# A change to a kernel

A Trainium2 kernel in raw Bass. Each change is traced through the code before it is run; then its result is given, and at the end why.

## The inputs

From the reference program:

~~~python
D_MODEL = 2048
BATCH = 1
SEQ = 256
DEPTH = 2
MIX_WIDTH = D_MODEL
A_HEAD_DIM = 64
A_WIDTH = 3 * D_MODEL // 8
A_Q_HEADS = A_WIDTH // A_HEAD_DIM
A_KV_HEADS = A_Q_HEADS // 3
A_GROUP = A_Q_HEADS // A_KV_HEADS
A_KV_WIDTH = A_KV_HEADS * A_HEAD_DIM
WINDOW = 128
ATTN_BLOCK = 128
ROPE_THETA = 500000.0
ROT_DIM = A_HEAD_DIM // 4
B_WIDTH = D_MODEL // 4
B_CONV_WIDTH = 31
C_HEAD_DIM = 128
C_HEADS = (MIX_WIDTH - A_WIDTH - B_WIDTH) // C_HEAD_DIM
C_WIDTH = C_HEADS * C_HEAD_DIM
C_CONV_WIDTH = 4
CHUNK = 64
EPS = 1e-6
MAX_POS_OFFSET = 4096
COL_SPLITS = (A_WIDTH, A_KV_WIDTH, A_KV_WIDTH, A_WIDTH,
              2 * B_WIDTH, B_WIDTH,
              3 * C_WIDTH, C_HEADS, C_HEADS, C_WIDTH)
IN_COLS = sum(COL_SPLITS)
EXPAND = 2
D_INNER = EXPAND * D_MODEL
PLE_DIM = 256
N_MIXERS = 2
POOL_WINDOWS = (2, 4, 8, 16)
N_POOL_GROUPS = len(POOL_WINDOWS)
POOL_GROUP_DIM = D_INNER // N_POOL_GROUPS
LRU_HEADS = 16
LRU_BLOCK = D_INNER // LRU_HEADS
CONV_WIDTH = 4
def setup_inputs(seed=0):
    out = dict(first_inputs(seed))
    for name, value in second_inputs(seed + 1).items():
        if name != "x":
            out[name + "_2"] = value
    return out
def setup_inputs(seed=0):
    import zlib
    import numpy as np
    out = dict(_drawn_inputs(seed))
    spreads = {}
    factors = {'norm_w': 2.894,
     'q_norm_w': 8.0,
     'k_norm_w': 8.0,
     'sinks': 18.051,
     'b_conv_b': 5.075,
     'b_ln_w': 8.0,
     'b_ln_b': 8.0,
     'b_pw_b': 6.482,
     'c_onorm_w': 5.056,
     'conv_b_2': 26.952,
     'lru_ba_2': 194.001,
     'lru_bx_2': 64.0,
     'g_ple_in_2': 32.84,
     'g_pre_2': 6.934,
     'g_post_2': 8.0,
     'pool_b_2': 8.0,
     'pool_scale_2': 8.0,
     'lru_wa_2': 4.732,
     'g_ple_out_2': 8.0}
    for name, (base, spread) in spreads.items():
        noise = np.random.default_rng([zlib.crc32(name.encode()), seed]).standard_normal(out[name].shape)
        drawn = base * np.exp(spread * noise) if base else spread * noise
        out[name] = __import__('jax').numpy.asarray(drawn.astype(out[name].dtype))
    for name, factor in factors.items():
        out[name] = (out[name] * factor).astype(out[name].dtype)
    return out
~~~

## The kernel

This version passes the check below. Parts that the changes do not touch are left out, as marked.

~~~python
import numpy as np
import concourse.bass as bass
from concourse import mybir
from contextlib import ExitStack
F32 = mybir.dt.float32
F32R = mybir.dt.float32r
I32 = mybir.dt.int32
ALU = mybir.AluOpType
ACT = mybir.ActivationFunctionType
AX = mybir.AxisListType
T = 256
NRAW = 3
NSPL = 3
SPLIT = ("w_in", "w_out", "w_in_2", "w_out_2", "w_ple_gate_2", "pool_w_2")
SLOT = 2048
LNEXP = "natural_log_exp_and_others"
SEMS = ("head", "tab", "pos", "x0", "x1", "x2", "x3", "w0", "w1", "w2", "saved", "back", "gpost", "gple", "pT", "out",
        "chunk", "half", "norm_p", "dn_p", "cf_p", "at_p",
        "hi", "ev_a", "norm_a", "dn_a", "cf_a", "at_a", "y_a", "u_a", "step_a", "post_a",
        "lo", "ev_v", "norm_v", "dn_v", "cf_v", "at_v", "y_v", "x_v", "uc_v", "d_v", "z_v", "step_v", "post_v")
def plan():
    ch = []
    def cols(name, l, c0, n, nkt=16, step=4):
# ... lines 24 to 35 stand in the diff
        cols("w_in", l, 1280, 512)
        cols("w_in", l, 1792, 256, step=8)
        late = ((6, 4), (10, 4), (14, 2))
        soon = ((0, 4), (4, 2))
        for part, gs in ((late, (0, 1)), (soon, (0, 1)), (late + soon, (2,)), (late + soon, (3,))):
            for g in gs:
                for k, n in part:
                    ch.append(("w_out", l, k, n, 512 * g, 512))
    def u(l, g, i):
        cols("w_in_2", l, 1024 * g + 512 * i, 512)
    def z(l, g, i):
        cols("w_in_2", l, 4096 + 1024 * g + 512 * i, 512)
    def o(l, g):
        for i in range(4):
            for k in (0, 4):
                ch.append(("w_out_2", l, 8 * g + k, 4, 512 * i, 512))
    def pool(g):
        for i in range(2):
            for k in (0, 4):
                ch.append(("pool_w_2", g, k, 4, 512 * i, 512))
    def gates(n):
        ch.append(("lru_w", 0, 8 * n, 8, 0, 256))
    def post(l):
        for g in range(2):
            ch.append(("w_ple_2", l, 0, 2, 1024 * g, 1024))
        for g in range(4):
            cols("w_ple_gate_2", l, 512 * g, 512)
# ... lines 63 to 119 left out
def table_order():
    first = ["ident", "eps", "norm_w"]
# ... lines 122 to 129 left out
class Signals:
    def __init__(self, nc, ctx):
        self.sem = {n: ctx.enter_context(nc.semaphore("s_" + n)) for n in SEMS}
        self.count = {}
        self.at = {}
        self.bank = {}
# ... lines 136 to 142 left out
    def to(self, name, *key):
        return self.sem[name], self.at[name, key] if self.final else 1
# ... lines 145 to 152 left out
class Waits:
    def __init__(self, e):
        self.e, self.seen = e, {}
    def wait_ge(self, sem, value):
        if self.seen.get(id(sem), 0) < value:
            self.seen[id(sem)] = value
# ... lines 159 to 173 stand in the diff
    chunks = plan()
    NCH = len(chunks)
    AT, NT = column_table()
    split_at = [c for c in range(NCH) if chunks[c][0] in SPLIT]
    split_no = {c: s for s, c in enumerate(split_at)}
    ctx = ExitStack()
    with ctx:
        TB = ctx.enter_context(nc.sbuf_tensor("TB", [128, NT], F32))
        SM = ctx.enter_context(nc.sbuf_tensor("SM", [128, 1056], F32))
        POSI = ctx.enter_context(nc.sbuf_tensor("POSI", [128, 8], I32))
        W = ctx.enter_context(nc.sbuf_tensor("W", [128, NRAW, SLOT], F32))
        WH = ctx.enter_context(nc.sbuf_tensor("WH", [128, NSPL, SLOT], F32R))
# ... lines 186 to 191 stand in the diff
        def over(name, off, shape, dt=F32):
            return nc.alloc_sbuf_tensor_at(name, shape, dt, offset=q_at + 4 * off)
        X = over("X", 10240, [128, 2, 2048])
        Y = over("Y", 0, [128, 16, 256])
# ... lines 196 to 201 left out
        PS = ctx.enter_context(nc.psum_tensor("PS", [128, 4096], F32))
        K = Signals(nc, ctx)
        up, to = K.up, K.to
        def tb(name, off=0, n=1):
            return TB[:, AT[name] + off:AT[name] + off + n]
        def tbl(name, n=128):
            return TB[:, AT[name]:AT[name] + n]
        def row(name, l):
            w = SHAPE[name][1]
            return TB[:, AT[name] + l * w:AT[name] + (l + 1) * w]
        def sc(off, n):
            assert off + n <= NQ - 4096, (off, n)
            return Q[:, 4096 + off:4096 + off + n]
        def quad(ap):
            return ap.rearrange("p (u c) -> p u c", u=4)
        def pair(ap):
            return ap.rearrange("p (a c) -> p a c", a=2)
        def bank(g, b):
            return PS[:, 1024 * (g % 2) + 512 * b:1024 * (g % 2) + 512 * b + 512]
        def sbank(*key):
            i = K.bank.get(key, 0)
# ... lines 223 to 225 left out
        DIAG = pair(SM[:, 704:960])
# ... lines 227 to 230 left out
        RAW = sc(0, 18 * 259).rearrange("p (i c) -> p i c", i=18)
        CT = sc(4662, 4608).rearrange("p (i c) -> p i c", i=18)
        CQ, CK, CV = sc(4662, 1536), sc(4662 + 1536, 1536), sc(4662 + 3072, 1536)
        o0 = 4662 + 4608
        KB, EG, DS, DI, KD = (sc(o0 + 1536 * k, 1536) for k in range(5))
        SS, VN = CK, KB[:, 0:768]
        UU, TT_, XX = sc(0, 1536), sc(1536, 1536), sc(3072, 1536)
# ... lines 238 to 244 stand in the diff
        GP, GL, JUNK = Q[:, 8192:10240], Q[:, 18432:20480], Q[:, 20480:20992]
        PT = Q[:, 21760:22272].rearrange("p (k t) -> p k t", k=2)
        ZT = Q[:, 8192:10240].rearrange("p (i c) -> p i c", i=8)
        PU, PA, PB = (Q[:, 18432 + 1088 * k:19520 + 1088 * k].rearrange("p (i c) -> p i c", i=4) for k in range(3))
        RAWL = Q[:, 14336:15372].rearrange("p (i c) -> p i c", i=4)
        UCS = (Q[:, 15372:16396], Q[:, 20512:21536])
        ucs = [v.rearrange("p (i c) -> p i c", i=4) for v in UCS]
# ... lines 252 to 261 left out
        for c, (name, l, k0, nk, c0, n) in enumerate(chunks):
            if name == "w_in" and c0 == 1792:
# ... lines 264 to 270 left out
        def sync(e, w):
            K_slot = [0]
            xv_d = xin.rearrange("(t p) c -> p t c", t=2)
            e.dma_start(TB[:, 0:NH], tab[:, 0:NH]).then_inc(*up("head", by=16))
# ... lines 275 to 278 left out
            for c, (name, l, k0, nk, c0, n) in enumerate(chunks):
                if c == NRAW:
                    e.dma_start(TB[:, NH:], tab[:, NH:]).then_inc(*up("tab", by=16))
# ... lines 282 to 292 left out
            for g in range(4):
                w.wait_ge(*to("x_v", "end", 1, g))
# ... lines 295 to 297 left out
        def gpsimd(e, w):
# ... lines 299 to 316 left out
            w.wait_ge(*to("y_v", "pool", 3, 1))
# ... lines 318 to 320 left out
            w.wait_ge(*to("y_v", "lru", 7, 1))
            pre_post(1)
        def tensor(e, w):
            begin, pump, finish = sides_of()
# ... lines 325 to 336 left out
            class Group:
# ... lines 338 to 342 left out
                def feed(self, kts=None, col=0, half=None):
# ... lines 344 to 357 left out
                    for kl, kt in enumerate(kts):
# ... lines 359 to 362 left out
                        for n_p, (wt, s) in enumerate(passes):
                            first = self.done == 0 and n_p == 0
                            last = self.done == self.nk - 1 and n_p == len(passes) - 1
                            end = kl == nk - 1 and n_p == len(passes) - 1
# ... lines 367 to 397 left out
            def proj(n, ncols, mode="cm"):
                Group(from_h, lambda kt: [("norm_v", n, "hl", kt)], ncols, mode, 16).all()
# ... lines 400 to 409 left out
            def delta_net(l):
# ... lines 411 to 495 left out
                for c in range(4):
# ... lines 497 to 501 left out
                    w.wait_ge(*to("dn_a", l, "wk", 2))
# ... lines 503 to 520 left out
                    for h in range(6):
                        cs = slice(256 * h + 64 * c, 256 * h + 64 * c + 64)
# ... lines 523 to 528 left out
                    yield
                yield
                w.wait_ge(*to("dn_a", l, "oo"))
                for k in range(3):
# ... lines 533 to 539 stand in the diff
                for m in range(4):
                    i = mm(b[:, 0:256], ones, ACC[:, m, :], start=(m == 0), stop=(m == 3))
                i.then_inc(*up("cf_p", l, "mu"))
                yield
                b = side(("cf", l, "var"), ("cf_a", l, "ln"))
                w.wait_ge(*to("cf_a", l, "sq"))
                for m in range(4):
                    i = mm(b[:, 0:256], ones, CFT[:, 256 * m:256 * m + 256], start=(m == 0), stop=(m == 3))
                i.then_inc(*up("cf_p", l, "var"))
                yield
            def attention(l):
                q4 = QK.rearrange("p (t n d) -> p t n d", t=2, n=16)
                kr = KR.rearrange("p (t n r d) -> p t n r d", t=2, n=4, r=2)
                qt = QT.rearrange("p (i t) -> p i t", i=6)
                kt2 = KT2.rearrange("p (i t) -> p i t", i=4)
# ... lines 555 to 596 left out
                av = AV.rearrange("p (t d) -> p t d", t=2)
# ... lines 598 to 600 left out
                for n in range(3):
                    b = side(("at", l, "av", n), ("at_v", l, "av", n))
                    for j in range(2):
                        for q in range(2):
                            h = 4 * n + 2 * j + q
                            o = b[64 * q:64 * q + 64, 256 * j:256 * j + 256]
                            vs = slice(64 * (h // 3), 64 * (h // 3) + 64)
                            mm(o[:, 0:128], av[:, 0, vs], s3[:, h, 0:128], start=(j == 0))
                            mm(o[:, 128:256], av[:, 0, vs], s3[:, h, 128:256], start=False, stop=False)
                            i = mm(o[:, 128:256], av[:, 1, vs], s3[:, h, 256:384], start=False)
# ... lines 611 to 628 stand in the diff
                proj(l, 512)
                proj(l, 256)
                def mk():
                    return Group(from_h, lambda kt: [("y_v", l, kt - kt % 2)], 512, "tm", 16)
                ga, gb = mk(), mk()
                for g in (ga, gb):
                    for _ in range(3):
                        g.feed()
                finish(att)
# ... lines 638 to 641 left out
            def out_part(l, g, halves=1):
                if l == 0:
                    def ready(kt):
                        return [("y_v", "pool", g, (kt - 8 * g) // 4)]
                else:
                    def ready(kt):
                        n = 2 * g + (kt - 8 * g) // 4
                        return [("y_v", "lru", n, (kt % 4) // 2 if n == 7 else 0)]
# ... lines 650 to 653 left out
            def pool_layer():
                def load_u(g):
                    proj(2, 512)
                    proj(2, 512)
# ... lines 658 to 669 left out
            def lru_layer():
                def gates(n):
                    c = here["c"]
                    ucv = ucs[n % 2]
# ... lines 674 to 722 left out
        def scalar(e, w):
            begin, pump, finish = sides_of()
            here = {"c": 0, "g": 0, "end": None}
            def act(o, a, f, *sig, **k):
                if here["end"]:
                    w.wait_ge(*here["end"])
                sig = sig or ("step_a",)
                e.activation(o, a, f, **k).then_inc(*up(*sig))
                here["end"] = (K.sem[sig[0]], K.count[sig[0]])
            def lnexp():
                e.preload_act_table_set(LNEXP)
            def high(c):
# ... lines 735 to 740 left out
                e.activation(WH[:, s % NSPL, 0:m], W[:, c % NRAW, 0:m], ACT.Copy).then_inc(*up("hi", c))
# ... lines 742 to 747 left out
            def group(n):
                for _ in range(n):
                    tick()
                here["g"] += 1
                w.wait_ge(*to("chunk", here["c"] - 1))
                return here["g"] - 1
# ... lines 754 to 775 left out
            def taps(l, i, n):
# ... lines 777 to 781 left out
            def delta_net(l, g4):
# ... lines 783 to 802 left out
                for k in range(6):
                    w.wait_ge(*to("dn_p", l, "ss", k))
                    act(rn[:, 512 * k:512 * k + 512], sbank("dn", l, "ss", k), ACT.Ln, "dn_a", l, "ln", k,
                        scale=1.0, bias=tb("eps"))
                act(rn, rn, ACT.Exp, "dn_a", l, "rn", scale=-0.5, bias=0.0)
# ... lines 808 to 810 left out
                for k in range(3):
                    w.wait_ge(*to("dn_p", l, "tu", k))
                    act(TT_[:, 512 * k:512 * k + 512], sbank("dn", l, "tu", k), ACT.Copy, "dn_a", l, "tu", k)
# ... lines 814 to 816 left out
                for _ in range(10):
                    yield
                for k in range(3):
                    for which, dst in (("uv", U2), ("wk", WT)):
                        w.wait_ge(*to("dn_p", l, which, k))
                        act(dst[:, 512 * k:512 * k + 512], sbank("dn", l, which, k), ACT.Copy, "dn_a", l, which, k)
                yield
                for c in range(4):
                    yield
                    w.wait_ge(*to("dn_p", l, "o", c))
                    act(OC.rearrange("p (h t) -> p h t", h=6)[:, :, 64 * c:64 * c + 64],
                        sbank("dn", l, "o", c)[:, 0:384].rearrange("p (h t) -> p h t", h=6), ACT.Copy,
# ... lines 829 to 834 left out
                for k in range(3):
                    w.wait_ge(*to("dn_p", l, "on", k))
                    act(KD[:, 512 * k:512 * k + 512], sbank("dn", l, "on", k), ACT.Ln, "dn_a", l, "on", k,
# ... lines 838 to 844 stand in the diff
                yield
                rs = CFT[:, 0:256]
                lnexp()
                w.wait_ge(*to("cf_p", l, "var"))
                act(rs, sbank("cf", l, "var")[:, 0:256], ACT.Ln, "cf_a", l, "ln", scale=1.0 / 512, bias=tb("eps"))
                act(rs, rs, ACT.Exp, "cf_a", l, "rs", scale=-0.5, bias=0.0)
                w.wait_ge(*to("cf_v", l, "nrm"))
                for m in range(4):
                    act(ACC[:, m, :], ACC[:, m, :], ACT.Silu, *(("cf_a", l, "silu") if m == 3 else ()),
                        scale=tb("b_ln_w", 4 * l + m), bias=tb("b_ln_b", 4 * l + m))
                yield
            def attention(l):
# ... lines 857 to 859 left out
                act(SQ, QK, ACT.Square, "at_a", l, "sq")
                lnexp()
                w.wait_ge(*to("at_v", l, "ss"))
                act(sm[:, 0:32], sm[:, 0:32], ACT.Ln, scale=1.0 / 64, bias=tb("eps"))
                act(sm[:, 0:32], sm[:, 0:32], ACT.Exp, "at_a", l, "rs", scale=-0.5, bias=0.0)
# ... lines 865 to 867 left out
                for k in range(5):
                    dst = QT[:, 512 * k:512 * k + 512] if k < 3 else KT2[:, 512 * (k - 3):512 * (k - 3) + 512]
                    w.wait_ge(*to("at_p", l, "qt", k))
                    act(dst, sbank("at", l, "qt", k), ACT.Copy, "at_a", l, "qt", k)
                yield
                def scores(q):
                    hs = slice(4 * q, 4 * q + 4)
                    w.wait_ge(*to("at_v", l, "mx", q))
                    for h in range(4 * q, 4 * q + 4):
                        for b_, (c0, c1) in enumerate(((0, 128), (128, 384))):
                            k = 12 * b_ + h
                            act(p3[:, h, c0:c1], s3[:, h, c0:c1], ACT.Exp, bias=sm[:, 56 + k:57 + k], scale=1.0,
                                accum_out=sm[:, 80 + k:81 + k])
                    act(es[:, :, hs], es[:, :, hs], ACT.Exp, "at_a", l, "es", q, scale=1.0, bias=0.0)
                def turned(q):
                    for n in range(3 * q, 3 * q + 3):
                        if n % 2:
                            w.wait_ge(*to("at_p", l, "turn", n))
                            act(AS[:, 512 * n:512 * n + 512], sbank("at", l, "turn", n), ACT.Copy,
# ... lines 887 to 896 left out
                turned(2)
                yield
                yield
# ... lines 900 to 905 stand in the diff
                        act(RAW[:, 4 * i + 2 * b:4 * i + 2 * b + 2, 3:259], pair(bank(g, b)), ACT.Copy,
# ... lines 907 to 933 stand in the diff
                    for t in range(2):
                        act(qv[:, t, 512 * i:512 * i + 512], bank(g, t), ACT.Copy, *(("ev_a", g) if t else ()))
# ... lines 936 to 941 stand in the diff
                for n, t0 in ((4, 0), (2, 4)):
                    g = group(n)
                    for b in range(n // 2):
                        act(Y[:, t0 + 2 * b:t0 + 2 * b + 2, :], pair(bank(g, b)), ACT.Silu,
                            *(("ev_a", g) if b == n // 2 - 1 else ()))
                def ysplit(k, *ready):
                    w.wait_ge(*to(*ready))
                    act(HH[:, k:k + 2, :], Y[:, k:k + 2, :], ACT.Copy, "y_a", l, k)
# ... lines 950 to 953 left out
                for _ in range(6):
                    tick()
                finish(att)
                for k in (0, 2, 4):
                    ysplit(k, "at_v", l, "av", k // 2)
                for _ in range(4):
# ... lines 960 to 963 left out
                for i in (2, 3):
                    g = group(5)
                    sumsq(1 + l, i, SQX, X, ("ev_v", g))
            def out_part(l, g, halves=1):
                for hf in range(halves):
                    for i in range(4):
                        gi = group(2 // halves)
# ... lines 971 to 976 left out
            def pool_layer():
# ... lines 978 to 986 left out
                def load_u(g):
                    for i in range(2):
                        gi = group(4)
                        if (g, i) != (0, 0):
                            finish(here["win"])
                            w.wait_ge(*to("d_v", *((g, 0) if i else (g - 1, 1))))
                        for b in range(2):
                            act(PU[:, 2 * b:2 * b + 2, 16:272], pair(bank(gi, b)), ACT.Copy,
                                *(("ev_a", gi) if b else ()))
                        here["win"] = begin(windows(g, i))
                mix_end = {}
                load_u(0)
                for g in range(4):
                    for i in range(2):
                        gi = group(4)
                        if g:
                            w.wait_ge(*to("y_v", "pool", g - 1, 1))
                        for b in range(2):
                            act(ZT[:, 4 * i + 2 * b:4 * i + 2 * b + 2, :], pair(bank(gi, b)), ACT.Silu,
                                *(("ev_a", gi) if b else ()))
# ... lines 1007 to 1009 left out
                    finish(here["win"])
                    for i in range(2):
                        gi = group(2)
                        w.wait_ge(*to("ev_v", gi))
                        if g:
                            w.wait_ge(*to("chunk", oend))
                        act(YH[:, 4 * i:4 * i + 4, :], ZT[:, 4 * i:4 * i + 4, :], ACT.Copy, "y_a", "pool", g, i)
                    mix_end[g] = here["c"] - 1
                    if g < 3:
# ... lines 1019 to 1029 stand in the diff
                        if k:
                            w.wait_ge(*to("chunk", gate_chunk[n]))
                        else:
                            w.wait_ge(*to("half", "gate", n))
                        for j in range(4):
# ... lines 1035 to 1041 stand in the diff
                        act(R[:, c_], R[:, c_], ACT.Exp, scale=1.0, bias=0.0)
                        act(SQ2[:, c_], R[:, c_], ACT.Square, "step_a", "sq", n, k)
                    yield
                    for k, c_ in enumerate(cut):
                        w.wait_ge(*to("step_v", "ta", n, k))
                        act(TA[:, c_], TA[:, c_], ACT.Sqrt, "step_a", "rt", n, k)
                    yield
                    for k in range(parts):
                        j0 = 4 * (n % 2) + m * k
                        w.wait_ge(*to("z_v", n, k))
                        if n > 1 and k == 0 and n // 2 > 0:
                            w.wait_ge(*to("chunk", o_end[n // 2 - 1]))
                        act(YH[:, j0:j0 + m, :], ZT[:, j0:j0 + m, :], ACT.Copy, "y_a", "lru", n, k)
                    yield
# ... lines 1056 to 1059 left out
                act(e_, e_, ACT.Exp, "step_a", "c8", scale=-1.0, bias=0.0)
                gate_chunk, o_end = {}, {}
                def load_u(n):
                    gi = group(4)
# ... lines 1064 to 1067 left out
                    for b in range(2):
                        act(RAWL[:, 2 * b:2 * b + 2, 3:259], pair(bank(gi, b)), ACT.Copy, *(("ev_a", gi) if b else ()))
                load_u(0)
                ch = None
                for n in range(8):
                    gi = group(4)
                    if n > 1:
                        w.wait_ge(*to("y_v", "lru", n - 2, 0))
                    for b in range(2):
                        t0 = 4 * (n % 2) + 2 * b
                        act(ZT[:, t0:t0 + 2, :], pair(bank(gi, b)), ACT.Silu, *(("ev_a", gi) if b else ()))
                    if n < 7:
                        load_u(n + 1)
                    if n % 2 == 0 and n > 0:
                        finish(ch)
                        out_part(1, n // 2 - 1)
                        o_end[n // 2 - 1] = here["c"] - 1
                    if ch:
                        finish(ch)
# ... lines 1087 to 1092 stand in the diff
            def post(l, n):
                rstd(3 + 4 * l, SM[:, 12:14])
                for i in range(4):
                    tick(again=i in (0, 2))
                    gi = here["g"]
# ... lines 1098 to 1102 left out
                    if i == 0:
                        w.wait_ge(*(to("y_v", "pool", 3, 1) if l == 0 else to("y_v", "lru", 7, 1)))
                    for t in range(2):
                        act(E[:, t, 512 * i:512 * i + 512], bank(gi, t), ACT.Copy, *(("ev_a", gi) if t else ()))
# ... lines 1107 to 1110 left out
                for i in range(4):
                    gi = group(4)
                    cs = slice(512 * i, 512 * i + 512)
                    for t in range(2):
                        act(O[:, t, cs], bank(gi, t), ACT.Sigmoid, *(("ev_a", gi) if t else ("post_a", "sg", l, i)))
# ... lines 1116 to 1147 left out
        def vector(e, w):
            begin, pump, finish = sides_of()
            here = {"c": 0, "g": 0, "end": None}
            def before():
                if here["end"]:
                    w.wait_ge(*here["end"])
# ... lines 1154 to 1158 left out
            def tt(o, a, b, op, *sig):
                before()
                e.tensor_tensor(o, a, b, op).then_inc(*after(sig))
            def stt(o, a, s, b, op0, op1, *sig):
                before()
                e.scalar_tensor_tensor(out=o, in0=a, scalar=s, in1=b, op0=op0, op1=op1).then_inc(*after(sig))
            def ts(o, a, s1, s2, op0, op1, *sig):
                before()
                if s2 is None:
                    e.tensor_scalar(o, a, s1, None, op0).then_inc(*after(sig))
                else:
                    e.tensor_scalar(o, a, s1, s2, op0, op1).then_inc(*after(sig))
# ... lines 1171 to 1179 left out
            def zero(o, *sig):
                before()
                e.memset(o, 0.0).then_inc(*after(sig))
# ... lines 1183 to 1195 left out
            def group(n):
                for _ in range(n):
                    tick()
                here["g"] += 1
                w.wait_ge(*to("chunk", here["c"] - 1))
                return here["g"] - 1
# ... lines 1202 to 1253 left out
            def taps(l, i, n, g):
                wo = AT["c_conv_w"] + 72 * l
                w.wait_ge(*to("ev_a", g))
                for k in range(4):
                    for m in range(n):
                        wk = TB[:, wo + 18 * k + 4 * i + m:wo + 18 * k + 4 * i + m + 1]
                        end = ("dn_v", l, "tap", i) if k == 3 and m == n - 1 else ()
# ... lines 1261 to 1266 left out
            def delta_net(l, zc):
# ... lines 1268 to 1345 left out
                zero(SS[:, 0:768], "dn_v", l, "s", 0)
# ... lines 1347 to 1349 left out
                for c in range(4):
# ... lines 1351 to 1360 left out
                    if c < 3:
                        for h in range(6):
                            w.wait_ge(*to("dn_p", l, "kv", c, h // 4))
                            stt(S2[:, 128 * h:128 * h + 128], S[:, 128 * h:128 * h + 128],
                                EG4[:, h, 64 * c + 63:64 * c + 64],
                                sbank("dn", l, "kv", c, h // 4)[:, 128 * (h % 4):128 * (h % 4) + 128],
                                ALU.mult, ALU.add, *(("dn_v", l, "s", c + 1) if h == 5 else ()))
# ... lines 1368 to 1370 left out
                stt(OC, OC, TB[:, AT["c_onorm_w"] + l:AT["c_onorm_w"] + l + 1], KD, ALU.mult, ALU.mult)
                yc = Y[:, 10:16, :].rearrange("p i c -> p (i c)")
                w.wait_ge(*to("ev_a", zc))
# ... lines 1374 to 1389 stand in the diff
                yield
                w.wait_ge(*to("cf_a", l, "rs"))
                tt(ACC, ACC, CFT[:, 0:256].unsqueeze(1).to_broadcast([128, 4, 256]), ALU.mult, "cf_v", l, "nrm")
                yield
            def attention(l):
                qk3 = QK.rearrange("p (n d) -> p n d", d=64)
                w.wait_ge(*to("at_a", l, "sq"))
                reduce(sm[:, 0:32], SQ.rearrange("p (n d) -> p n d", d=64), ALU.add, "at_v", l, "ss")
# ... lines 1398 to 1405 left out
                q4 = QK.rearrange("p (t n d) -> p t n d", t=2, n=16)
# ... lines 1407 to 1416 left out
                tt(x2, r4[2], r4[3], ALU.add)
                kr = KR.rearrange("p (t n r d) -> p t n r d", t=2, n=4, r=2)
# ... lines 1419 to 1426 left out
                parts = ((0, 128), (128, 384))
# ... lines 1428 to 1439 left out
                def weights(q):
                    hs = slice(4 * q, 4 * q + 4)
                    w.wait_ge(*to("at_a", l, "es", q))
                    tt(den[:, :, hs], den[:, :, hs], es[:, :, hs], ALU.add)
                    recip(den[:, :, hs], den[:, :, hs])
                    for b_, (c0, c1) in enumerate(parts):
# ... lines 1446 to 1468 left out
                for n in range(3):
                    ya = Y[:, 2 * n:2 * n + 2, :].rearrange("p i c -> p (i c)")
                    w.wait_ge(*to("at_p", l, "av", n))
                    w.wait_ge(*to("ev_a", 20 * l + 15))
# ... lines 1473 to 1478 stand in the diff
                    g = group(4)
                    if i == 4:
                        src = pair(bank(g, 1)[:, 0:32])
                        for k in range(2):
                            copy(gs[:, 120 + 12 * k:132 + 12 * k].rearrange("p (h t) -> p h t", h=6),
# ... lines 1484 to 1505 stand in the diff
                w.wait_ge(*to("ev_a", g - 4))
                for m in range(4):
                    stt(Y[:, 6 + m, :], bank(g, m // 2)[:, 256 * (m % 2):256 * (m % 2) + 256],
                        tb("b_pw_b", 4 * l + m), Y[:, 6 + m, :], ALU.add, ALU.mult, *(("ev_v", g) if m == 3 else ()))
                group(4)
                group(2)
                def ysplit(k):
                    w.wait_ge(*to("y_a", l, k))
                    tt(HL[:, k:k + 2, :], Y[:, k:k + 2, :], HH[:, k:k + 2, :].bitcast(F32), ALU.subtract, "y_v", l, k)
                def add_x(i, g):
                    w.wait_ge(*to("back", l))
                    for t in range(2):
                        v = X[:, t, 512 * i:512 * i + 512]
                        tt(v, v, bank(g, t), ALU.add, *(("ev_v", g) if t else ()))
                for k in (6, 8, 10, 12, 14):
                    ysplit(k)
                for _ in range(6):
                    tick()
                finish(att)
                for k in (0, 2, 4):
                    ysplit(k)
                for _ in range(4):
# ... lines 1528 to 1532 left out
                for i in (2, 3):
                    add_x(i, group(5))
            def out_part(l, g, halves=1):
                for hf in range(halves):
                    for i in range(4):
                        gi = group(2 // halves)
# ... lines 1539 to 1547 left out
            def pool_layer():
                def windows(g, i, gi):
                    w.wait_ge(*to("ev_a", gi))
# ... lines 1551 to 1570 left out
                def load_u(g):
                    for i in range(2):
                        gi = group(4)
# ... lines 1574 to 1580 left out
                for g in range(4):
                    for i in range(2):
                        gi = group(4)
                    w.wait_ge(*to("ev_a", gi))
# ... lines 1585 to 1589 left out
                    for i in range(2):
                        gi = group(2)
# ... lines 1592 to 1597 left out
                        tt(YL[:, 4 * i:4 * i + 4, :], ZT[:, 4 * i:4 * i + 4, :],
                           YH[:, 4 * i:4 * i + 4, :].bitcast(F32), ALU.subtract, "y_v", "pool", g, i)
# ... lines 1600 to 1602 left out
            def lru_layer():
                wo = AT["conv_w_2"]
                def conv(n, g):
                    ucv = ucs[n % 2]
                    w.wait_ge(*to("ev_a", g))
                    if n > 1:
                        w.wait_ge(*to("chunk", gate_chunk[n - 2]))
                    for k in range(4):
                        for m in range(4):
                            i = 4 * n + m
                            wk = TB[:, wo + 32 * k + i:wo + 32 * k + i + 1]
                            if k == 0:
                                ts(ucv[:, m, :], RAWL[:, m, 0:256], wk, tb("conv_b_2", i), ALU.mult, ALU.add)
                            else:
                                stt(ucv[:, m, :], RAWL[:, m, k:k + 256], wk, ucv[:, m, :], ALU.mult, ALU.add,
                                    *(("uc_v", n) if k == 3 and m == 3 else ()))
                def chain(n, gi, zg):
                    parts = 2 if n == 7 else 1
                    m = 4 // parts
                    cut = [slice(256 * m * k, 256 * m * (k + 1)) for k in range(parts)]
                    UC = UCS[n % 2]
                    v3 = lambda ap: ap.rearrange("p (i c) -> p i c", i=m)
                    w.wait_ge(*to("ev_a", gi))
                    for k, c_ in enumerate(cut):
# ... lines 1627 to 1633 stand in the diff
                    for k, c_ in enumerate(cut):
                        w.wait_ge(*to("step_a", "sq", n, k))
                        stt(TA[:, c_], SQ2[:, c_], 1.0, TA[:, c_], ALU.add, ALU.mult)
                        ts(TA[:, c_], TA[:, c_], 0.0, None, ALU.max, None, "step_v", "ta", n, k)
                    yield
                    j0 = 4 * (n % 2)
                    for k, c_ in enumerate(cut):
                        w.wait_ge(*to("step_a", "rt", n, k))
                        tt(IG[:, c_], IG[:, c_], TA[:, c_], ALU.mult)
                        for j in range(m * k, m * (k + 1)):
                            js = slice(256 * j, 256 * j + 256)
                            before()
                            e.tensor_tensor_scan(TA[:, js], R[:, js], IG[:, js], 0.0, ALU.mult, ALU.add).then_inc(
                                *after(()))
                        zv = ZT[:, j0 + m * k:j0 + m * (k + 1), :]
                        w.wait_ge(*to("ev_a", zg))
                        tt(zv, zv, v3(TA[:, c_]), ALU.mult, "z_v", n, k)
                    for k in range(parts):
                        js = slice(j0 + m * k, j0 + m * (k + 1))
                        w.wait_ge(*to("y_a", "lru", n, k))
                        tt(YL[:, js, :], ZT[:, js, :], YH[:, js, :].bitcast(F32), ALU.subtract, "y_v", "lru", n, k)
                    yield
                w.wait_ge(*to("norm_v", 4, "hl", 15))
                ts(ng, TB[:, AT["lru_L_2"]:AT["lru_L_2"] + 32], -1.0, None, ALU.mult, None, "step_v", "ng")
                softplus(c8, ng, SM[:, 960:1056], 32, "step_a", "c8")
                ts(c8, c8, -8.0, None, ALU.mult, None)
                zero(RAWL[:, :, 0:3], "step_v", "raw0")
                gate_chunk = {}
                conv(0, group(4))
# ... lines 1663 to 1680 left out
            def post(l, n):
# ... lines 1682 to 1694 left out
                for i in range(4):
                    g = group(4)
                    cs = slice(512 * i, 512 * i + 512)
                    for t in range(2):
                        w.wait_ge(*(to("ev_a", g) if t else to("post_a", "sg", l, i)))
# ... lines 1700 to 1728 left out
        for f, _ in engines:
# ... lines 1730 to 1733 left out
        def _(e):
            sync(e, Waits(e))
        @block.gpsimd
        def _(e):
            gpsimd(e, Waits(e))
        @block.tensor
        def _(e):
            tensor(e, Waits(e))
        @block.vector
        def _(e):
            vector(e, Waits(e))
        @block.scalar
        def _(e):
            scalar(e, Waits(e))
def kernel(**inputs):
    import concourse.bacc as bacc
# ... lines 1750 to 1755 left out
    total = sum(128 * nk * n for _, _, _, nk, _, n in ch)
# ... lines 1757 to 1763 left out
    cols = []
    for name in table_order():
        if name in const:
            cols.append(const[name])
        elif name in CHAN:
            cols.append(arr[name].reshape(-1, 128).T)
        else:
            cols.append(np.broadcast_to(arr[name].reshape(1, -1), (128, arr[name].size)))
    tab = np.ascontiguousarray(np.concatenate(cols, axis=1))
    pT = np.ascontiguousarray(arr["p_2"][:, 0].reshape(2, 256, 2, 128).transpose(3, 0, 2, 1).reshape(128, 1024))
    arrays = {
        "wall": wall, "tab": tab, "pT": pT,
        "pos": np.ascontiguousarray(arr["positions"].reshape(2, 128).T),
# ... lines 1777 to 1783 stand in the diff
    xsave = nc.dram_tensor("xsave", (256, 2048), F32, kind="Internal").ap()
    program(nc, d["wall"], d["tab"], d["pos"], d["pT"], d["x"], d["g_post"], d["g_ple_out"], xsave, out)
    r = run(nc, [{"in_" + n: a for n, a in arrays.items()}], core_ids=[0])
    return r.results[0]["out_0"].reshape(1, 256, 2048)
~~~

## The check

Each version is built for the chip and then run in the instruction-level simulator with its race detector on. The run must end, and the outputs must be finite and agree with the reference within bounds. A version can fail by a data race, a semaphore race, a deadlock, NaN or inf, wrong values, a read of memory that it has not written, or a refusal by the build. The simulator fills memory that was never written with NaN and refuses most reads of bytes that still belong to an earlier tile.

## Change 1, to the kernel above

~~~diff
--- before.py
+++ after.py
@@ -24,12 +24,12 @@
         for k in range(0, nkt, step):
             ch.append((name, l, k, min(step, nkt - k), c0, n))
     for l in range(2):
-        for i in range(4):
-            cols("w_in", l, 3584 + 512 * i, 512)
+        for c in (2048, 2560, 3584, 4096, 4608, 5120):
+            cols("w_in", l, c, 512)
         cols("w_in", l, 5632, 268)
         cols("w_in", l, 5900, 512)
         cols("w_in", l, 6412, 256, step=8)
-        for c in (2048, 2560, 3072, 0, 512):
+        for c in (3072, 0, 512):
             cols("w_in", l, c, 512)
         cols("w_in", l, 1024, 256, step=8)
         cols("b_pw_w", l, 0, 512, nkt=4)
@@ -159,15 +159,17 @@
             self.e.wait_ge(sem, value)
 def sides_of():
     active = []
+    def move(g):
+        if next(g, active) is active:
+            active.remove(g)
     def pump():
         for g in list(active):
-            if next(g, active) is active:
-                active.remove(g)
+            move(g)
     def finish(g):
         while g in active:
-            pump()
-    def begin(g):
-        active.append(g)
+            move(g)
+    def begin(g, first=False):
+        active.insert(0 if first else len(active), g)
         return g
     return begin, pump, finish
 def program(nc, wall, tab, pos_d, pT_d, xin, gpost_d, gplo_d, xsave, out):
@@ -186,6 +188,7 @@
         WL = ctx.enter_context(nc.sbuf_tensor("WL", [128, NSPL, SLOT], F32R))
         HH = ctx.enter_context(nc.sbuf_tensor("HH", [128, 16, 256], F32R))
         HL = ctx.enter_context(nc.sbuf_tensor("HL", [128, 16, 256], F32R))
+        QA = ctx.enter_context(nc.sbuf_tensor("QA", [128, 2560], F32))
         NQ = 22320
         Q = ctx.enter_context(nc.sbuf_tensor("Q", [128, NQ], F32))
         q_at = nc.sbuf_base - 4 * NQ
@@ -238,7 +241,7 @@
         RV, RW, U2, WT, OC = KB, CV, TT_, XX, DS
         HB = sc(16950, 1144).rearrange("p (m c) -> p m c", m=4)
         CFT = sc(16950, 1024)
-        QK, KR, AV, QT, KT2 = sc(0, 2048), sc(2048, 1024), sc(3072, 512), sc(3584, 1536), sc(5120, 1024)
+        QK, AV, KR, QT, KT2 = QA[:, 0:2048], QA[:, 2048:2560], sc(2048, 1024), sc(3584, 1536), sc(5120, 1024)
         AP_, AS, SQ = sc(6144, 4608), sc(10752, 4608), sc(5120, 2048)
         SQX = sc(0, 512)
         ACC = Y[:, 0:4, :]
@@ -533,7 +536,7 @@
                     b = side(("dn", l, "on", k), ("dn_a", l, "on", k))
                     mm(b, ones, DI[:, 512 * k:512 * k + 512]).then_inc(*up("dn_p", l, "on", k))
             def conformer(l):
-                for _ in range(16):
+                for _ in range(62):
                     yield
                 b = side(("cf", l, "mu"), ("cf_v", l, "mu"))
                 w.wait_ge(*to("cf_v", l, "taps"))
@@ -611,18 +614,19 @@
                     i.then_inc(*up("at_p", l, "av", n))
                 yield
             def block1(l):
+                proj(l, 512)
+                proj(l, 512)
+                cf = begin(conformer(l))
                 for i in range(5):
                     proj(l, 512 if i < 4 else 256, "cm" if i < 4 else "cm+")
-                dn = begin(delta_net(l))
+                dn = begin(delta_net(l), first=True)
                 proj(l, 512)
                 proj(l, 256)
-                for _ in range(3):
-                    proj(l, 512)
-                cf = begin(conformer(l))
-                finish(dn)
+                proj(l, 512)
                 proj(l, 512, "tm")
                 proj(l, 512, "tm")
                 proj(l, 256, "tm")
+                finish(dn)
                 finish(cf)
                 att = begin(attention(l))
                 Group(lambda kt: ACC[:, kt, :], lambda kt: [("cf_a", l, "silu")], 512, "cm", 4).all()
@@ -838,7 +842,7 @@
                         scale=1.0 / 128, bias=tb("eps"))
                 act(KD, KD, ACT.Exp, "dn_a", l, "onr", scale=-0.5, bias=0.0)
             def conformer(l):
-                for _ in range(16):
+                for _ in range(62):
                     yield
                 w.wait_ge(*to("cf_v", l, "mu"))
                 act(CFT, ACC.rearrange("p m c -> p (m c)"), ACT.Square, "cf_a", l, "sq")
@@ -900,6 +904,16 @@
                 yield
             def block1(l):
                 w.wait_ge(*to("norm_v", l, "hl", 15))
+                g = group(4)
+                for b in range(2):
+                    act(HB[:, 2 * b:2 * b + 2, 30:286], pair(bank(g, b)), ACT.Copy, *(("ev_a", g) if b else ()))
+                g = group(4)
+                if l:
+                    w.wait_ge(*to("y_v", 0, 4))
+                for b in range(2):
+                    act(Y[:, 6 + 2 * b:8 + 2 * b, :], pair(bank(g, b)), ACT.Tanh, *(("ev_a", g) if b else ()),
+                        scale=0.5, bias=0.0)
+                cf = begin(conformer(l))
                 for i in range(5):
                     g = group(4)
                     for b in range(2 if i < 4 else 1):
@@ -907,27 +921,16 @@
                             *(("ev_a", g) if b or i == 4 else ()))
                     tp = begin(taps(l, i, 4 if i < 4 else 2))
                 finish(tp)
-                dn = begin(delta_net(l, g))
+                dn = begin(delta_net(l, g), first=True)
                 for n, t0 in ((4, 10), (2, 14)):
                     g = group(n)
-                    if l:
-                        w.wait_ge(*to("y_v", 0, 14))
                     for b in range(n // 2):
                         act(Y[:, t0 + 2 * b:t0 + 2 * b + 2, :], pair(bank(g, b)), ACT.Silu,
                             *(("ev_a", g) if b == n // 2 - 1 else ()))
                 g = group(4)
-                for b in range(2):
-                    act(HB[:, 2 * b:2 * b + 2, 30:286], pair(bank(g, b)), ACT.Copy, *(("ev_a", g) if b else ()))
-                g = group(4)
-                for b in range(2):
-                    act(Y[:, 6 + 2 * b:8 + 2 * b, :], pair(bank(g, b)), ACT.Tanh, *(("ev_a", g) if b else ()),
-                        scale=0.5, bias=0.0)
-                g = group(4)
                 w.wait_ge(*to("cf_v", l, "hb"))
                 for b in range(2):
                     act(Y[:, 6 + 2 * b:8 + 2 * b, :], pair(bank(g, b)), ACT.Silu, *(("ev_a", g) if b else ()))
-                cf = begin(conformer(l))
-                finish(dn)
                 qv = QK.rearrange("p (t c) -> p t c", t=2)
                 for i in range(2):
                     g = group(4)
@@ -936,6 +939,7 @@
                 g = group(2)
                 for t in range(2):
                     act(AV[:, 256 * t:256 * t + 256], bank(g, t)[:, 0:256], ACT.Copy, *(("ev_a", g) if t else ()))
+                finish(dn)
                 finish(cf)
                 att = begin(attention(l))
                 group(1)
@@ -1019,11 +1023,7 @@
                         load_u(g + 1)
                 out_part(0, 3)
             def lru_layer():
-                def chain(n, gi):
-                    parts = 2 if n == 7 else 1
-                    m = 4 // parts
-                    cut = [slice(256 * m * k, 256 * m * (k + 1)) for k in range(parts)]
-                    ucv = ucs[n % 2]
+                def evict_gates(n, gi):
                     if n:
                         w.wait_ge(*to("y_v", "lru", n - 1, 0))
                     for k, (dst, bias) in enumerate(((R, "lru_ba_2"), (IG, "lru_bx_2"))):
@@ -1035,7 +1035,11 @@
                             act(dst[:, 256 * j:256 * j + 256],
                                 bank(gi + k, j // 2)[:, 256 * (j % 2):256 * (j % 2) + 256], ACT.Sigmoid,
                                 *(("ev_a", gi + k) if j == 3 else ()), bias=tb(bias, 4 * n + j), scale=1.0)
-                    yield
+                def chain(n, gi):
+                    parts = 2 if n == 7 else 1
+                    m = 4 // parts
+                    cut = [slice(256 * m * k, 256 * m * (k + 1)) for k in range(parts)]
+                    ucv = ucs[n % 2]
                     for k, c_ in enumerate(cut):
                         w.wait_ge(*to("step_v", "la", n, k))
                         act(TA[:, c_], R[:, c_], ACT.Tanh, scale=-1.0, bias=0.0)
@@ -1087,6 +1091,7 @@
                     tick()
                     gate_chunk[n] = here["c"] - 1
                     here["g"] += 2
+                    evict_gates(n, here["g"] - 2)
                     ch = begin(chain(n, here["g"] - 2))
                 finish(ch)
                 out_part(1, 3, halves=2)
@@ -1374,16 +1379,16 @@
                 tt(yc, yc, OC, ALU.mult, "dn_v", l, "y")
             def conformer(l):
                 wo = AT["b_conv_w"] + 124 * l
-                for s in range(16):
-                    for k in (2 * s, 2 * s + 1):
-                        for m in range(4):
-                            wk = TB[:, wo + 4 * k + m:wo + 4 * k + m + 1] if k < 31 else None
-                            end = ("cf_v", l, "taps") if k == 30 and m == 3 else ()
-                            if k == 0:
-                                ts(ACC[:, m, :], HB[:, m, 0:256], wk, tb("b_conv_b", 4 * l + m), ALU.mult, ALU.add)
-                            elif k < 31:
-                                stt(ACC[:, m, :], HB[:, m, k:k + 256], wk, ACC[:, m, :], ALU.mult, ALU.add, *end)
-                    yield
+                for k in range(31):
+                    for m in range(4):
+                        wk = TB[:, wo + 4 * k + m:wo + 4 * k + m + 1]
+                        end = ("cf_v", l, "taps") if k == 30 and m == 3 else ()
+                        if k == 0:
+                            ts(ACC[:, m, :], HB[:, m, 0:256], wk, tb("b_conv_b", 4 * l + m), ALU.mult, ALU.add)
+                        else:
+                            stt(ACC[:, m, :], HB[:, m, k:k + 256], wk, ACC[:, m, :], ALU.mult, ALU.add, *end)
+                        if m % 2:
+                            yield
                 w.wait_ge(*to("cf_p", l, "mu"))
                 stt(ACC, sbank("cf", l, "mu")[:, 0:256].unsqueeze(1).to_broadcast([128, 4, 256]), -1.0 / 512, ACC,
                     ALU.mult, ALU.add, "cf_v", l, "mu")
@@ -1473,6 +1478,14 @@
                     tt(ya, ya, sbank("at", l, "av", n), ALU.mult, "at_v", l, "av", n)
                 yield
             def block1(l):
+                zero(HB[:, :, 0:30])
+                group(4)
+                g = group(4)
+                w.wait_ge(*to("ev_a", g))
+                yb = Y[:, 6:10, :]
+                ts(yb, yb, 0.5, 0.5, ALU.mult, ALU.add)
+                tt(HB[:, :, 30:286], HB[:, :, 30:286], yb, ALU.mult, "cf_v", l, "hb")
+                cf = begin(conformer(l))
                 w.wait_ge(*to("saved", l))
                 zero(RAW[:, :, 0:3])
                 for i in range(5):
@@ -1484,22 +1497,14 @@
                                  src[:, :, 6 * k:6 * k + 6].rearrange("p t h -> p h t"), *(("ev_v", g) if k else ()))
                     tp = begin(taps(l, i, 4 if i < 4 else 2, g))
                 finish(tp)
-                dn = begin(delta_net(l, g + 2))
+                dn = begin(delta_net(l, g + 2), first=True)
                 group(4)
                 group(2)
-                zero(HB[:, :, 0:30])
                 group(4)
-                g = group(4)
-                w.wait_ge(*to("ev_a", g))
-                yb = Y[:, 6:10, :]
-                ts(yb, yb, 0.5, 0.5, ALU.mult, ALU.add)
-                tt(HB[:, :, 30:286], HB[:, :, 30:286], yb, ALU.mult, "cf_v", l, "hb")
-                group(4)
-                cf = begin(conformer(l))
-                finish(dn)
                 group(4)
                 group(4)
                 group(2)
+                finish(dn)
                 finish(cf)
                 att = begin(attention(l))
                 g = group(1)
@@ -1627,7 +1632,6 @@
                         i = 4 * n + m * k
                         tt(v3(R[:, c_]), v3(R[:, c_]), c8[:, i:i + m].unsqueeze(2).to_broadcast([128, m, 256]), ALU.mult,
                            "step_v", "la", n, k)
-                    yield
                     w.wait_ge(*to("ev_a", gi + 1))
                     tt(IG, IG, UC, ALU.mult)
                     yield
@@ -1777,7 +1781,7 @@
         "x": np.ascontiguousarray(arr["x"].reshape(256, 2048)),
         "g_post": np.ascontiguousarray(arr["g_post_2"]), "g_ple_out": np.ascontiguousarray(arr["g_ple_out_2"]),
     }
-    nc = bacc.Bacc("TRN2", target_bir_lowering=False, num_devices=1)
+    nc = bacc.Bacc("TRN2", target_bir_lowering=False, num_devices=1, dynamic_dma_scratch_size=4096)
     d = {n: nc.dram_tensor("in_" + n, a.shape, mybir.dt.from_np(a.dtype), kind="ExternalInput").ap()
          for n, a in arrays.items()}
     out = nc.dram_tensor("out_0", (256, 2048), F32, kind="ExternalOutput").ap()
~~~

### Trace

**Step 1, inventory.**
- `plan`: the `w_in` order becomes 2048, 2560, 3584…5120, 5632, 5900, 6412, 3072, 0, 512, 1024.
- `sides_of`: `finish` moves one generator only; `begin` may insert at the front.
- SBUF: new `QA` of 2560 fp32; `QK` and `AV` move there; DMA scratch is set to 4096.
- Conformer: 62 yields on three engines.
- `block1` on three engines: the HB/tanh groups come first, and `finish(dn)` comes after the tm groups.
- LRU: scalar `evict_gates` is split out; one yield goes from each of the scalar and vector chains.

**Step 2, chunks against groups.** Tensor runs 512, 512, four 512, 256 `cm+`, 512, 256, 512, tm 512, tm 512, tm 256. The plan gives 2048, 2560; 3584, 4096, 4608, 5120; 5632 (268 wide); 5900; 6412; 3072; 0; 512; 1024. Chunk counts are 4,4 | 4,4,4,4,4 | 4,2 | 4 | 4,4,2. Scalar ticks the same counts, and so does vector: 4,4, five 4s, 4,2,4,4,4,2. All total 48.

**Step 3, group indices.** For l=0, HB is 0, tanh 1, RAW 2–6, z 7–8, the 3072 gate 9, q/k 10–11, v 12 and `b_pw` 13. Vector's `delta_net(l, g + 2)` has g=6, so zc=8, the second z eviction. `ev_a, g - 4` with g=13 is 9, the Silu of Y[6:10]. `20 * l + 15` still names the last gate group, since the count is unchanged. Whether tensor's bank-release code depends on where the `cm+` group stands lies in lines 344–357, which are left out; its mode string still accompanies it.

**Step 4, HB and tanh operands.** HB is sc(16950,1144), ending at 18094 of 18224. KD ends at 9270+5·1536=16950, so dn buffers stop where HB starts. Scalar writes columns 30:286 after `norm_v hl 15`; vector zeros 0:30, which is disjoint. Vector multiplies after `ev_a g` of group 1, which follows the group 0 eviction on the same ordered semaphore. Scalar overwrites Y[6:10] with Silu only after `cf_v hb`. `if l: w.wait_ge(*to("y_v", 0, 4))` names the last split of the order 6…14, 0, 2, 4, so it covers the removed wait on 14 as well.

**Step 5, ACC earlier.** ACC is Y[0:4], Q 0..1024. Vector now writes it beside RAW and dn work. Scalar's z writes go to Y[10:16], RAW starts at Q 4096, and X is at 10240. Vector itself made the last layer 0 reads of Y[0:4], after `y_a` for scalar's. X is still guarded by `saved` before taps write CT (Q 8758 up). HB and ACC do not touch X, so moving them ahead of `saved` is harmless.

**Step 6, QA.** Scalar writes QK and AV before `finish(dn)`. QA overlaps no delta-net buffer. In layer 1 scalar waits on chunks far later than tensor's layer 0 `av` matmuls. KR, SQ, QT and KT2 remain in sc and are written in attention. Could scalar's SQ at 5120..7168 hit CQ/CK while dn is live? By attention scalar has finished dn, which waits `dn_p on`, and tensor signals that after its last reads of CQ and CK. That closes the reuse.

**Step 7, space.** SM 4224, POSI 32, W, WH and WL 24576 each, HH and HL 16384 each, Q 89280: 200032 bytes. With a 16 KiB scratch, about 212,800 left about 12,800 for TB, and that version fitted. Now 200032+10240=210272, and with the 4096-byte scratch about 14,800 is left, above about 12,800. `QA` precedes `Q`, so `q_at` still finds Q's start. The gpsimd transfers sit in left-out lines; the visible X is 256 row pieces, about 16 per engine, small against a 4096-byte ring line of 256 descriptors of 16 bytes.

**Step 8, conformer yields.** Vector yields at m=1 and m=3 for 31 k values: 62. Tensor and scalar use `range(62)`. Pumps before `finish(dn)`: at two per chunk, 40 for RAW plus 2·(4+2+4+4+4+2)=40, so 80. The conformer, with its 62 tap yields and two more, has ended on all three engines. `finish(dn)` moves dn alone; cf asks for its `mu` side bank between the 23rd and 24th dn steps on every engine. No tap steps remain for `finish(cf)`.

**Step 9, dn pumping.** Previously dn had 2·(4+2+4+4+4)=36 pumps; now 40, with the first 36 at the same group boundaries. dn needs 29 moves, so it has ended before the two-chunk v group. A tensor step that needed a later scalar step would deadlock, but the three engines advance equally and the visible delta-net parts show matched yields. Lines 411–495 are not printed.

**Step 10, `finish(tp)`.** It used to move every active generator. Now only the i=4 one does. Active is [cf, tp4]: tp3 received the eight pumps of group i=4 and vector's needs five. On vector the k loop has four passes; with one yield per pass the fourth emits `dn_v tap 3` before this point. Scalar's body (777–781) is not printed: if it holds eight or more leading yields, its Silu for slots 12–15 would land after dn's first segment, because dn is inserted first. Slots 0–11 (q, k) belong to i=0..2, which had at least eight pumps. Slots 12–15 are V, and the visible first dn work is `ss` over q and k, six blocks of 512. V would be late only if its consumer waited for an earlier count. This stays open as the main risk.

**Step 11, LRU.** `evict_gates` uses `gate_chunk[n]`, set just above, and no `m` or `parts`. It blocks on `y_v lru n-1 0`, which needs `y_a` of chain n−1; scalar has already run `finish(ch)`. The gate chunk is not in SPLIT, so tensor needs no later scalar conversion for it. At n=0 the wait is skipped. At n=7 the halves use `cut` in `chain` only. Vector's `IG*UC` now follows `la` directly, but `step_v la` is incremented first and `ev_a gi+1` still guards IG, so scalar's Tanh can proceed. Each side lost one yield.

**Step 12, other `finish` users.** `win`, `ch` and `att` each have one significant active generator, so single movement changes nothing there. The new vector operands are the old ones relocated, legal as before.

**Step 13, weighing.** No printed line gives a failure. The riskiest new access is the early Y[6:10] tanh in layer 1, closed by the `y_v 0 4` wait. The residual doubt is tp3's ordering against dn, which would appear as a data race. The forecast is a pass.

Verdict before the run: it passes the check (chance of passing: 70 in 100).

### Result

The version passed the check. It also gave the right result on a Trainium2 chip.

## Why change 1 passed

A near version deadlocked:

~~~text
DeadlockException: Deadlock detected!
simulate(): machine quiescent with 40 timeline(s) still parked — deadlock:
  Core 0: DVE waits for PE, PE waits for ACT, ACT waits for DVE.
  Core 0: DVE is stuck at I-18810 (EventSemaphore, just before kernel.py:1167): s_cf_p (Sem120) is 0 and must be
~~~

From that version to this one:

~~~diff
--- before.py
+++ after.py
@@ -160,11 +160,13 @@
 def sides_of():
     active = []
+    def move(g):
+        if next(g, active) is active:
+            active.remove(g)
     def pump():
         for g in list(active):
-            if next(g, active) is active:
-                active.remove(g)
+            move(g)
     def finish(g):
         while g in active:
-            pump()
+            move(g)
     def begin(g, first=False):
         active.insert(0 if first else len(active), g)
~~~

The easiest place to break is the longer overlap of `conformer` with `delta_net`. On DVE, `conformer` yields 62 times (31 taps, two yields each) and then runs `w.wait_ge(*to("cf_p", l, "mu"))`. PE signals `cf_p mu` only after its own 62 yields and `w.wait_ge(*to("cf_v", l, "taps"))`.

At `finish(tp)`, which only ACT and DVE have, the list holds `cf` and the last `tp`. Each of the 20 RAW chunks pumps twice, so `cf` has had 40 moves there and 22 of its 62 yields remain. The line that keeps this right is `move(g)` inside `finish`: only `tp` advances, so all three engines meet the conformer's waits at the same step of the delta net.

The near version called `pump()` there, so every round also moved `cf`. The rounds last until that engine's own `tp` ends: five on ACT and DVE, and none on PE, which has no `tp`. DVE therefore reached the `mu` wait at its 18th `dn` step, while PE signals `cf_p mu` only at its 23rd.

The message agrees: DVE is stuck with `s_cf_p` at 0, while "PE waits for ACT, ACT waits for DVE". The waits of PE and ACT are not named; likely PE's belongs to `delta_net`, and ACT's is for `cf_v mu`, a DVE result queued behind the `mu` wait. The rule comes from the code, since an engine's stream is fixed in emitted order, and from the message.

The trace in hindsight. The forecast was right. Step 8's "`finish(dn)` moves dn alone" holds for every `finish`, and `finish(tp)` on ACT and DVE is the one that decided it. It did not follow what moving `cf` along with `tp` would do, which the near version shows.



Steps 8 and 9 rest on the left-out `tick`. Step 9's "advance equally" and "matched yields" also rest on left-out parts of `delta_net`: none of DVE's yields there is printed. Step 10 guesses the yields of `taps`, step 3 leaves bank release open, and step 7 infers the gpsimd transfers from left-out lines. The pass, with the race detector on, settles those doubts for this version in the simulator. The separate chip run gave the right result.

To carry over. When generators that wait across engines are made to overlap longer, check what each `finish` advances besides its target, and whether that extra progress can put one engine's wait ahead of work the other engines still need.
